# A change to a kernel

A Trainium2 kernel in Tile for eight cores. Each change is traced through the code before it is run; then its result is given, and at the end why.

## The inputs

From the reference program:

~~~python
D_MODEL = 1024
BATCH = 1
SEQ = 512
DEPTH = 1
HEAD_DIM = 64
RMS_EPS = 1e-6
DSWA_PATTERNS = ((128, 1), (512, 4), (2048, 16))
DSWA_HEADS_PER_GROUP = 4
DSWA_HEADS = len(DSWA_PATTERNS) * DSWA_HEADS_PER_GROUP
DSWA_BLOCK = 128
A_WIDTH = DSWA_HEADS * HEAD_DIM
GLA_HEADS = 4
GLA_DK = D_MODEL // 2 // GLA_HEADS
GLA_DV = D_MODEL // GLA_HEADS
GLA_GATE_RANK = 16
GLA_TAU = 16.0
GLA_CHUNK = 64
DSA_HEADS = 12
IDX_HEADS = 8
IDX_DIM = 64
IDX_TOPK = 256
DSA_QBLOCK = 128
REL_BUCKETS = 32
REL_MAX_DIST = 2048
N_BIAS_HEADS = DSWA_HEADS + DSA_HEADS
D_FF = -(-8 * D_MODEL // (3 * 256)) * 256
PLE_DIM = 256
_IN_WIDTHS = (
    A_WIDTH, A_WIDTH, A_WIDTH,
    GLA_HEADS * GLA_DK, GLA_HEADS * GLA_DK,
    GLA_HEADS * GLA_DV, GLA_HEADS * GLA_DV, GLA_GATE_RANK,
    DSA_HEADS * HEAD_DIM, HEAD_DIM, HEAD_DIM,
    IDX_HEADS * IDX_DIM, IDX_DIM, IDX_HEADS,
)
N_IN = sum(_IN_WIDTHS)
kernel_name = "hybrid_dswa_gla_dsa_gated_block"
_drawn_inputs = setup_float32
def setup_float32(seed: int = 0) -> dict:
    key = jax.random.key(0)
    ks = iter(jax.random.split(key, 32))
    def nrm(shape, scale):
        return jax.random.normal(next(ks), shape, jnp.float32) * scale
    def gain(shape):
        return 1.0 + nrm(shape, 0.05)
    D = D_MODEL
    return {
        "x": nrm((BATCH, SEQ, D), 1.0),
        "p": nrm((DEPTH, BATCH, SEQ, PLE_DIM), 1.0),
        "rel_bias": nrm((REL_BUCKETS, N_BIAS_HEADS), 0.2),
        "norm_mix": gain((DEPTH, D)),
        "w_in": nrm((DEPTH, D, N_IN), D ** -0.5),
        "qn_a": gain((DEPTH, HEAD_DIM)),
        "kn_a": gain((DEPTH, HEAD_DIM)),
        "qn_c": gain((DEPTH, HEAD_DIM)),
        "kn_c": gain((DEPTH, HEAD_DIM)),
        "w_alpha2": nrm((DEPTH, GLA_GATE_RANK, GLA_HEADS * GLA_DK), GLA_GATE_RANK ** -0.5),
        "b_alpha": nrm((DEPTH, GLA_HEADS * GLA_DK), 0.1),
        "gla_norm": gain((DEPTH, GLA_DV)),
        "w_out_a": nrm((DEPTH, DSWA_HEADS_PER_GROUP * HEAD_DIM, D), (DSWA_HEADS_PER_GROUP * HEAD_DIM) ** -0.5),
        "w_out_b": nrm((DEPTH, GLA_HEADS * GLA_DV, D), (GLA_HEADS * GLA_DV) ** -0.5),
        "w_out_c": nrm((DEPTH, DSA_HEADS * HEAD_DIM, D), (DSA_HEADS * HEAD_DIM) ** -0.5),
        "w_gate": nrm((DEPTH, D, 3 * D), D ** -0.5),
        "b_gate": nrm((DEPTH, 3 * D), 0.1),
        "w_o": nrm((DEPTH, D, D), D ** -0.5),
        "norm_ffn": gain((DEPTH, D)),
        "w_ffn_gate": nrm((DEPTH, D, D_FF), D ** -0.5),
        "w_ffn_up": nrm((DEPTH, D, D_FF), D ** -0.5),
        "w_ffn_down": nrm((DEPTH, D_FF, D), D_FF ** -0.5),
        "norm_ple": gain((DEPTH, D)),
        "w_ple_gate": nrm((DEPTH, D, D), D ** -0.5),
        "w_ple_proj": nrm((DEPTH, PLE_DIM, D), PLE_DIM ** -0.5),
    }
def setup_float32(seed=0):
    import zlib
    import numpy as np
    out = dict(_drawn_inputs(seed))
    spreads = {}
    factors = {'qn_a': 8.0,
     'kn_a': 8.0,
     'qn_c': 8.0,
     'kn_c': 8.0,
     'b_alpha': 3.862,
     'gla_norm': 3.583,
     'b_gate': 4.271,
     'norm_ple': 22.812,
     'rel_bias': 4.822}
    for name, (base, spread) in spreads.items():
        noise = np.random.default_rng([zlib.crc32(name.encode()), seed]).standard_normal(out[name].shape)
        drawn = base * np.exp(spread * noise) if base else spread * noise
        out[name] = __import__('jax').numpy.asarray(drawn.astype(out[name].dtype))
    for name, factor in factors.items():
        out[name] = (out[name] * factor).astype(out[name].dtype)
    return out
def setup_inputs():
    return {k: jnp.asarray(v).astype(jnp.bfloat16) for k, v in setup_float32(0).items()}
~~~

## The kernel

This version passes the check below. Parts that the changes do not touch are left out, as marked.

~~~python
import math
import ml_dtypes
import numpy as np
import concourse.bass as bass
from concourse import mybir
BF = mybir.dt.bfloat16
F32 = mybir.dt.float32
AF = mybir.ActivationFunctionType
ALU = mybir.AluOpType
AX = mybir.AxisListType
NEG = -1e30
GROUPS = [list(range(8))]
# ... lines 13 to 20 left out
TC0 = 0
TC1 = 1022
TC2 = 1278
TCC = 1534
TW = 2112
# ... lines 26 to 34 left out
def _onehot_tables():
# ... lines 36 to 39 left out
    cc = _onehot(d, d >= 0)
    return g0, g12, cc
def kernel(tc, ins, outs):
    nc = tc.nc
    out = outs[0]
    V, S, P, T, Y = nc.vector, nc.scalar, nc.gpsimd, nc.tensor, nc.sync
# ... lines 46 to 54 left out
    pid = Y.partition_id()
    hh = (pid >> 1).with_bounds(min_val=0, max_val=3)
    pp = (pid & 1).with_bounds(min_val=0, max_val=1)
    gpid = P.partition_id()
    gpp = (gpid & 1).with_bounds(min_val=0, max_val=1)
    x_d = ins["x"][0]
    w_in = ins["w_in"][0]
    import contextlib
    with contextlib.ExitStack() as es:
        W = es.enter_context(tc.tile_pool(name="w", bufs=1))
        R8 = es.enter_context(tc.tile_pool(name="r8", bufs=8))
        R = es.enter_context(tc.tile_pool(name="r", bufs=2))
        PS = es.enter_context(tc.tile_pool(name="ps", bufs=6, space=bass.MemoryType.PSUM))
        PT = es.enter_context(tc.tile_pool(name="pt", bufs=2, space=bass.MemoryType.PSUM))
        DR = es.enter_context(tc.tile_pool(name="dr", bufs=1, space=bass.MemoryType.DRAM))
        groups = [("wc", "wple"), ("wob", "mrD"), ("uG", "fT"), ("acc", "LC"), ("wab", "wo", "oAll"), ("wg", "wfd"),
                  ("oh", "rG"), ("tabs", "nA"), ("uTR", "wf"), ("biasC", "mF"), ("xgf", "work", "zf0"), ("bpack", "rsbA"), ("junk", "hT"),
                  ("uo", "zf2", "prs"), ("ika", "zf1", "h2"), ("xo", "qkA"), ("biasA", "mG"), ("kva", "oR"), ("iqn", "oB"), ("iqs", "vA")]
        TAGS = {n: "s%d" % i for i, g in enumerate(groups) for n in g}
        B1 = {"qin", "kin", "kend", "vB", "kendT", "attT", "sqo", "yg0", "yg1", "yg2", "GT", "sqf", "fo", "sqe", "eo", "oT"}
        B2 = set()
        def wt(shape, name, dt=BF):
            return W.tile(shape, dt, name=name, tag=TAGS.get(name, name))
        def at(shape, name, dt=BF):
            if name in B1:
                return R8.tile(shape, dt, name=name, tag="b1")
            if name in B2:
                return R.tile(shape, dt, name=name, tag="rst")
            return W.tile(shape, dt, name=name, tag=TAGS.get(name, name))
        def ps(name="ps"):
            return PS.tile([128, 512], F32, name=name, tag="ps")
        def pst(name="pst"):
            return PT.tile([128, 1024], BF, name=name, tag="pt")
        dma_log = []
        def wdma(out, in_):
            d = Y.dma_start(out=out, in_=in_)
            size = 1
            for n in out.shape:
                size *= n
            dma_log.append((d, size))
            ahead = 0
            for e, sz in reversed(dma_log[:-1]):
                ahead += sz
                if ahead >= 4 * 65536 * 2:
                    tc.add_manual_dep(d.ins, e.ins.name, mybir.DependencyInfo(mybir.DependencyClass.Sync, mybir.DependencyReason.DATA), reason="bounded queue")
                    break
        xo = wt([64, 1024], "xo")
        Y.dma_start(out=xo[:], in_=x_d[bass.ds(pid * 64, 64), :])
        cst = wt([128, 384], "cst")
        S.dma_start(out=cst[:], in_=c_cst[:, :])
        idb, jb, gm = cst[:, 0:128], cst[:, 128:256], cst[:, 256:384]
        gcol = wt([128, 3, 8], "gcol")
# ... lines 107 to 114 stand in the diff
        for hf in range(2):
            Y.dma_start(out=cm[64 * hf:64 * hf + 64, :], in_=bass.AP(c_cm, 448 - 64 * pid + 256 * hf, [[1, 64], [1, 256]]))
        oh = wt([33, TW], "oh")
        Y.dma_start(out=oh[:, TC0:TC1], in_=c_g0[:, bass.ds(2 - 2 * pp, 1022)])
        Y.dma_start(out=oh[:, TC1:TCC], in_=c_g12[:, :])
        Y.dma_start(out=oh[:, TCC:TW], in_=c_cc[:, bass.ds(448 - 64 * pid, 578)])
        rb = wt([33, 16], "rb")
        V.memset(rb[:], 0.0)
        V.memset(rb[32:33, :], 1.0)
        Y.dma_start(out=rb[0:32, 0:3], in_=ins["rel_bias"][:, 0:12].rearrange("b (g h) -> b g h", h=4)[:, :, bass.ds(hh, 1)].rearrange("b g o -> b (g o)"))
        Y.dma_start(out=rb[0:32, 3:15], in_=ins["rel_bias"][:, 12:24])
        colb = wt([128, 16], "colb")
        V.memset(colb[:], 0.0)
        def col(src, off, dst_p, c, dims, n):
# ... lines 129 to 140 stand in the diff
        wb = wab[:, 0:4096].rearrange("p (j k n) -> p j k n", j=4, k=8)
        wa = wab[:, 4096:8704].rearrange("p (k t s) -> p k t s", k=8, t=9)
        for j, off in enumerate([hh * 128 + 2304, hh * 128 + 2816, hh * 256 + pp * 128 + 3328, hh * 256 + pp * 128 + 4352]):
# ... lines 144 to 170 stand in the diff
        P.memset(onesf[:], 1.0)
        mhalf = wt([128, 1], "mhalf", F32)
        P.memset(mhalf[:], -0.5)
        scm = wt([128, 512], "scm")
        P.memset(scm[:], 1.0)
        P.memset(scm[:, 0::64], 0.0)
        iif = wt([128, 64], "iif", F32)
        P.tensor_copy(iif[0:64, :], idb[0:64, 0:64])
        P.tensor_copy(iif[64:128, :], idb[64:128, 64:128])
        iib = wt([128, 2, 128], "iib")
        P.memset(iib[:], 0.0)
        jj = wt([64, 128], "jj", F32)
# ... lines 183 to 186 left out
        colf = wt([128, 16], "colf", F32)
        V.tensor_copy(colf[:], colb[:])
        V.tensor_scalar(out=colf[:, 0:1], in0=colb[:, 0:1], scalar1=0.125, scalar2=None, op0=ALU.mult)
        V.tensor_scalar(out=colf[:, 2:3], in0=colb[:, 2:3], scalar1=0.125, scalar2=None, op0=ALU.mult)
        V.tensor_scalar(out=colf[:, 5:6], in0=colb[:, 5:6], scalar1=0.5, scalar2=None, op0=ALU.mult)
        V.tensor_scalar(out=colf[:, 7:10], in0=colb[:, 7:10], scalar1=0.5, scalar2=None, op0=ALU.mult)
        def rsqrt(out_ap, in_ap, n, scale, parts):
            tmp = R.tile([128, 16], F32, name="rsm", tag="rsm")
            V.tensor_scalar(out=tmp[0:parts, 0:n], in0=in_ap, scalar1=scale, scalar2=EPS, op0=ALU.mult, op1=ALU.add)
            P.tensor_tensor(out=out_ap, in0=tmp[0:parts, 0:n], in1=mhalf[0:parts, :].to_broadcast([parts, n]), op=ALU.pow)
        def row_bcast(rs, n, name):
            dg = R.tile([64, 4, 64], F32, name="dg_" + name, tag="dg")
            V.tensor_tensor(out=dg[:, 0:n, :], in0=iif[0:64, :].unsqueeze(1).to_broadcast([64, n, 64]), in1=rs.unsqueeze(2).to_broadcast([64, n, 64]), op=ALU.mult)
            pb = ps("pbc_" + name)
            T.matmul(pb[:, 0:64 * n], onesf[:], dg[:, 0:n, :], start=True, stop=True)
            return pb
# ... lines 203 to 205 left out
        xgf = at([128, 8, 64], "xgf", F32)
        uo = at([128, 8, 2, 64], "uo")
# ... lines 208 to 213 left out
        junk = at([64, 1024], "junk")
# ... lines 215 to 231 left out
        V.tensor_tensor(out=ikf[:], in0=pki[:, 0:64], in1=rsbI[:], op=ALU.mult)
        mI = at([128, 2, 64], "mI")
        V.tensor_copy(mI[:, 0, :], ikf[:])
        V.tensor_tensor(out=mI[:, 1, :], in0=ikf[:], in1=mI[:, 0, :], op=ALU.subtract)
        xgn = xgf[:, :, ::-1]
        uo1 = at([128, 8, 64], "uo1")
        V.tensor_tensor(out=uo1[:], in0=xgn, in1=rsbI[:].unsqueeze(1).to_broadcast([128, 8, 64]), op=ALU.mult)
# ... lines 239 to 243 left out
        ika = at([128, 8, 2, 64], "ika")
        uG = at([128, 8, 8, 64], "uG")
        alT = at([16, 8, 64], "alT")
        with tc.collective(replica_groups=GROUPS, shared_outs=[ika[:], uG[:], alT[:]], sems=3) as cc:
            sems = cc.sems
            incs = [cc.remote_dma_broadcast_einops(ika[:].rearrange("p r s c -> p r (s c)"), mI[:].rearrange("p s c -> p (s c)"), remote_sem=sems[0], repeat="R p f -> S p R f"),
                    cc.remote_dma_broadcast_einops(uG[:].rearrange("p r k c -> p r (k c)"), uo1[:].rearrange("p k c -> p (k c)"), remote_sem=sems[1], repeat="R p f -> S p R f"),
                    cc.remote_dma_broadcast_einops(alT[:], alo[:], remote_sem=sems[2], repeat="R p f -> S p R f")]
            for i, t_ in enumerate([ika, uG, alT]):
                cc.wait_inc(sems[i], incs[i], acquire=[t_[:]])
# ... lines 254 to 256 left out
        iqn = at([128, 2, 256], "iqn")
        S.copy(iqn[:, 0, :], pq[:, 0:256])
        V.tensor_tensor(out=iqn[:, 1, :], in0=pq[:, 0:256], in1=iqn[:, 0, :], op=ALU.subtract)
        iqs = at([128, 4, 2, 64], "iqs")
# ... lines 261 to 264 left out
        for k in range(8):
            for s in range(2):
                for e in range(2):
                    T.matmul(pw[64 * e:64 * e + 64, 0:8], uo[:, k, s, :], wc[:, k, 1472:1480], start=(k == 0 and s == 0), stop=(k == 7 and s == 1))
        iws = at([128, 4], "iws", F32)
        for e in range(2):
            V.tensor_copy(iws[64 * e:64 * e + 64, :], pw[64 * e:64 * e + 64, 0:8].rearrange("p (t e) -> p t e", e=2)[:, :, e])
        prr = ps("prr")
        T.matmul(prr[:, 0:1], jj[:], rso[:], start=True, stop=True)
        rsr = at([128, 2], "rsr", F32)
        V.tensor_copy(rsr[:, 0:1], prr[:, 0:1])
        V.scalar_tensor_tensor(out=rsr[:, 1:2], in0=rsr[:, 0:1], scalar=1.0 / 64, in1=rsr[:, 0:1], op0=ALU.mult, op1=ALU.mult)
        pk = ps("pk")
# ... lines 278 to 283 stand in the diff
        T.matmul(pss[0:64, 0:1], sqk[:], ones[0:64, 0:1], start=True, stop=True)
        rs2 = at([64, 1], "rs2", F32)
        V.scalar_tensor_tensor(out=rs2[:], in0=rso[:], scalar=1.0 / 64, in1=rso[:], op0=ALU.mult, op1=ALU.mult)
        rsk = at([64, 1], "rsk", F32)
        rsqrt(rsk[:], pss[0:64, 0:1], 1, rs2[:, 0:1], 64)
        V.tensor_tensor(out=rsk[:], in0=rsk[:], in1=rso[:], op=ALU.mult)
        kg = at([64, 64], "kg", F32)
        S.activation(kg[:], pk[0:64, 0:64], AF.Copy, scale=colf[0:64, 1:2])
        V.tensor_tensor(out=mk[:, 64:128], in0=pk[0:64, 64:128], in1=rsbI[0:64, :], op=ALU.mult)
        pb = row_bcast(rsk[:], 1, "k")
        V.tensor_tensor(out=mk[:, 0:64], in0=pb[0:64, 0:64], in1=kg[:], op=ALU.mult)
        kva = at([64, 8, 128], "kva")
        with tc.collective(replica_groups=GROUPS, shared_outs=[kva[:]], sems=1) as cc:
# ... lines 297 to 318 stand in the diff
        with tc.high_priority():
            cur = score[:]
            for r in range(16):
                V.max(vals[:, 8 * r + 1:8 * r + 9], cur)
                if r < 15:
                    nxt = work[:, r % 2, :]
                    V.match_replace(out=nxt, in_to_replace=vals[:, 8 * r + 1:8 * r + 9], in_values=cur, imm_value=-3e38)
# ... lines 326 to 328 left out
            S.copy(oth[64:128, :], vals[0:64, :])
# ... lines 330 to 334 left out
            V.tensor_scalar(out=selm[:], in0=score[:], scalar1=thr[:, 0:1], scalar2=NEG, op0=ALU.is_lt, op1=ALU.mult)
        tabs = at([16, TW], "tabs")
        for j in range(5):
            pb = ps("pb")
            n = min(512, TW - 512 * j)
            T.matmul(pb[0:16, 0:n], rb[:], oh[:, 512 * j:512 * j + n], start=True, stop=True)
            S.copy(tabs[:, 512 * j:512 * j + n], pb[0:16, 0:n])
        tabd = DR.tile([16, TW], BF, name="tabd")
        Y.dma_start(out=tabd[:], in_=tabs[:])
        td = tabd[:]
        def tab_ap(off, dims):
            return bass.AP(td.tensor, off + td.offset, dims)
# ... lines 347 to 357 stand in the diff
            V.tensor_copy(uT[:, k:k + 2, :].rearrange("p k (r c) -> p k r c", r=8), uG[:, :, k:k + 2, :].rearrange("p r k c -> p k r c"))
        uR = uTR[:, :, 512:768].rearrange("p k (f t) -> p k f t", f=2)
        P.tensor_copy(uR, uT.rearrange("p k (t f) -> p k f t", f=4)[:, :, bass.ds(gpp * 2, 2), :])
        def proj_all(dst, lhs):
            for k in range(8):
                T.matmul(dst, lhs(k), uG[:, :, k, :], start=(k == 0), stop=(k == 7))
        bpack = at([128, 5, 512], "bpack", F32)
        pz = ps("pz")
        T.matmul(pz[:], wa2[:], alT[:].rearrange("p r c -> p (r c)"), start=True, stop=True)
        zab = bpack[:, 0, :]
        S.activation(zab, pz[:], AF.Abs, bias=colf[:, 6:7])
        zmn = bpack[:, 1, :]
# ... lines 370 to 376 stand in the diff
        S.activation(ep, bcum, AF.Exp, scale=1.0 / 16)
        en = bpack[:, 4, :]
        S.activation(en, bcum, AF.Exp, scale=-1.0 / 16)
        pbq = ps("pbq")
        proj_all(pbq[:], lambda k: wb[:, 0, k, :])
        qin = at([128, 512], "qin")
        V.scalar_tensor_tensor(out=qin[:], in0=pbq[:], scalar=128 ** -0.5, in1=ep, op0=ALU.mult, op1=ALU.mult)
        pbk = ps("pbk")
        proj_all(pbk[:], lambda k: wb[:, 1, k, :])
# ... lines 386 to 392 stand in the diff
            for k in range(8):
                T.matmul(pv[:, a * 128:(a + 1) * 128], uT[:, k, a * 128:(a + 1) * 128], wb[:, 2, k, :], start=(k == 0), stop=(k == 7))
        S.copy(vB[:], pv[:].rearrange("p (a d) -> p a d", a=4))
        pr = ps("pbr")
        proj_all(pr[:], lambda k: wb[:, 3, k, :])
        th = bpack[:, 2, :]
# ... lines 399 to 404 stand in the diff
        sqq = at([128, 384], "sqq")
        S.activation(sqq[:], pcq[:, 0:384], AF.Square)
        pss = ps("pssq")
        for t in range(6):
            for e in range(2):
                sl = slice(64 * e, 64 * e + 64)
                T.matmul(pss[sl, t:t + 1], sqq[sl, t * 64:(t + 1) * 64], ones[sl, 0:1], start=True, stop=True)
        rsq = at([128, 6], "rsq", F32)
        rsqrt(rsq[:], pss[:, 0:6], 6, rsr[:, 1:2], 128)
        V.tensor_scalar(out=rsq[:], in0=rsq[:], scalar1=rsr[:, 0:1], scalar2=None, op0=ALU.mult)
        qT2 = at([64, 6, 2, 64], "qT2")
        for e in range(2):
            sl = slice(64 * e, 64 * e + 64)
            S.activation(qT2[:, :, e, :], pcq[sl, 0:384].rearrange("p (t q) -> p t q", t=6), AF.Copy, scale=colf[sl, 0:1])
        vC = at([128, 4, 64], "vC")
        pt = pst("pt_v")
        for a in range(8):
            pb_ = 64 * (a % 2)
            T.transpose(pt[pb_:pb_ + 64, (a // 2) * 64:(a // 2) * 64 + 64], kva[:, a, 64:128], idb[0:64, 0:64])
        S.copy(vC[:], pt[:, 0:256].rearrange("p (a d) -> p a d", a=4))
        kT = kva[:, :, 0:64]
        LC = at([128, 6, 512], "LC", F32)
        for t in range(6):
            pl = ps("plC")
# ... lines 429 to 461 stand in the diff
        wpp, wpg = wple[:, 0:2, :], wple[:, 2:10, :]
        kendT = at([128, 4, 128], "kendT")
        pt = pst("pt_ke")
        for a in range(4):
            T.transpose(pt[:, a * 128:(a + 1) * 128], kend[:, 2 * a:2 * a + 2, :], idb[:])
        S.copy(kendT[:], pt[:, 0:512].rearrange("p (a d) -> p a d", a=4))
        patt = ps("patt")
        for a in range(4):
            T.matmul(patt[:, a * 128:(a + 1) * 128], kin[:, a * 128:(a + 1) * 128], qin[:, a * 128:(a + 1) * 128], start=True, stop=True)
        attT = at([128, 4, 128], "attT")
        V.tensor_tensor(out=attT[:], in0=patt[:].rearrange("p (a d) -> p a d", a=4), in1=gm[:].unsqueeze(1).to_broadcast([128, 4, 128]), op=ALU.mult)
# ... lines 473 to 479 left out
        for n in range(1, 7):
            a, b = n // 2, n % 2
            V.scalar_tensor_tensor(out=stf[:, n, :], in0=stf[:, n - 1, :], scalar=ep[:, 64 * n + 63:64 * n + 64], in1=pkv[b][:, a * 128:(a + 1) * 128], op0=ALU.mult, op1=ALU.add)
        S.copy(stb[:], stf)
        ptq, ptk = pst("pt_aq"), pst("pt_ak")
        for r in range(2):
            T.transpose(ptq[:, r * 128:(r + 1) * 128], nA[:, 5 * r:5 * r + 2, :], jb[:])
            for i, n, m_ in ((1, 2, jb), (2, 3, idb), (3, 4, idb)):
                T.transpose(ptq[64:128, 256 * i + r * 128:256 * i + 128 + r * 128], nA[:, 5 * r + n, :], m_[:])
        for a in range(4):
            T.transpose(ptk[0:64, a * 128:(a + 1) * 128], nA[:, 10 + a, :], idb[:])
        qkA = at([128, 1024], "qkA")
        qkB = at([64, 512], "qkB")
        S.activation(qkA[:, 0:256], ptq[:, 0:256], AF.Copy, scale=colf[:, 2:3])
# ... lines 494 to 506 stand in the diff
            for b in range(2):
                n = 2 * a + b
                if n >= 1:
                    T.matmul(poT[:, n * 64:(n + 1) * 64], stb[:, n - 1, :], qin[:, n * 64:(n + 1) * 64], start=False, stop=(b == 1))
        mB = at([128, 8, 66], "mB")
        P.memset(mB[:, :, 64:66], 0.0)
        V.scalar_tensor_tensor(out=mB[:, :, 0:64], in0=poT[:].rearrange("p (s c) -> p s c", s=8), scalar=colf[:, 5:6], in1=sr.rearrange("p (s c) -> p s c", s=8), op0=ALU.mult, op1=ALU.mult)
        sqo = at([128, 512], "sqo")
        S.activation(sqo[:], poT[:], AF.Square)
# ... lines 516 to 519 left out
        V.tensor_tensor(out=mB[0:64, :, 65], in0=pss[0:64, 0:8], in1=mB[0:64, :, 64], op=ALU.subtract)
        rB = at([128, 8, 66], "rB")
        with tc.collective(replica_groups=GROUPS, shared_outs=[rB[:]], sems=1) as cc:
# ... lines 523 to 607 stand in the diff
        oC = at([128, 6, 64], "oC")
        nmC = at([128, 6], "nmC", F32)
        lC = at([128, 6], "lC", F32)
        for g in range(2):
            poC = ps("poC")
            for t in range(3 * g, 3 * g + 3):
                V.tensor_tensor_reduce(out=LC[:, t, :], in0=LC[:, t, :], in1=pm[:], scale=-1.0, scalar=3e38, op0=ALU.add, op1=ALU.min, accum_out=nmC[:, t:t + 1])
                pC = R.tile([128, 512], BF, name="pCe", tag="pAe")
                S.activation(pC[:], LC[:, t, :], AF.Exp, bias=nmC[:, t:t + 1], scale=-1.0, accum_out=lC[:, t:t + 1])
                pt = pst("pt_pC")
                for j in range(4):
                    T.transpose(pt[:, j * 128:(j + 1) * 128], pC[:, j * 128:(j + 1) * 128], idb[:])
                pTC = R.tile([128, 512], BF, name="pTC", tag="pTA")
                V.tensor_copy(pTC[:], pt[:, 0:512])
                for j in range(4):
                    T.matmul(poC[:, (t % 3) * 64:(t % 3) * 64 + 64], pTC[:, j * 128:(j + 1) * 128], vC[:, j, :], start=(j == 0), stop=(j == 3))
            gs = slice(3 * g, 3 * g + 3)
            lr = at([128, 3], "lr%d" % g, F32)
            V.reciprocal(lr[:], lC[:, gs])
            oCr = at([128, 3, 64], "oCr%d" % g)
            V.tensor_tensor(out=oCr[:], in0=poC[:, 0:192].rearrange("p (t d) -> p t d", t=3), in1=lr[:].unsqueeze(2).to_broadcast([128, 3, 64]), op=ALU.mult)
            pt = pst("pt_oC")
            for t in range(3):
                T.transpose(pt[0:64, t * 128:(t + 1) * 128], oCr[:, t, :], idb[:])
# ... lines 632 to 637 stand in the diff
            V.tensor_tensor(out=GT[:, 4 * h:4 * h + 4], in0=GAB[:, 4 * h:4 * h + 4], in1=ygc[:, 4 * h:4 * h + 4], op=ALU.add)
        ph = ps("ph")
        for f in range(8):
            for k in range(8):
                T.matmul(ph[:, f * 64:(f + 1) * 64], wo[:, k, f * 128:(f + 1) * 128], GT[:, k, :], start=(k == 0), stop=(k == 7))
        hT = at([128, 8, 64], "hT", F32)
        for h in range(2):
            sl = slice(4 * h, 4 * h + 4)
            V.tensor_tensor(out=hT[:, sl], in0=ph[:, 256 * h:256 * h + 256].rearrange("p (k c) -> p k c", k=4), in1=xoT[:, sl, ::-1], op=ALU.add)
        def row_stats(h_tile, nm_):
            sq = at([128, 8, 64], "sq" + nm_)
# ... lines 649 to 658 left out
        rsbA = at([128, 8, 64], "rsbA", F32)
        with tc.collective(replica_groups=GROUPS, shared_outs=[fT[0], fT[1], rsbA[:]], sems=3) as cc:
            sems = cc.sems
            incs = []
            for h in range(2):
                sl = slice(4 * h, 4 * h + 4)
                V.tensor_tensor(out=fo[:, sl], in0=hT[:, sl], in1=gcol[:, 1, sl].unsqueeze(2).to_broadcast([128, 4, 64]), op=ALU.mult)
                incs.append(cc.remote_dma_broadcast_einops(fT[h].rearrange("p s k c -> p s (k c)"), fo[:, sl].rearrange("p k c -> p (k c)"), remote_sem=sems[h], repeat="R p f -> S p R f"))
            pb = row_stats(hT, "f")
            rsm = at([128, 64], "rsmf", F32)
            V.tensor_scalar(out=rsm[:], in0=pb[:, 0:64], scalar1=0.5, scalar2=None, op0=ALU.mult)
            incs.append(cc.remote_dma_broadcast_einops(rsbA[:], rsm[:], remote_sem=sems[2], repeat="R p f -> S p R f"))
            cc.wait_inc(sems[0], incs[0], acquire=[fT[0]])
            cc.wait_inc(sems[1], incs[1], acquire=[fT[1]])
            cc.wait_inc(sems[2], incs[2], acquire=[rsbA[:]])
        rsv = rsbA[:].rearrange("p s c -> p (s c)")
        mF = at([128, 3, 512], "mF")
# ... lines 676 to 697 left out
        h2 = at([128, 8, 64], "h2", F32)
        with tc.collective(replica_groups=GROUPS, shared_outs=[rD[:, 0], rD[:, 1]], sems=2) as cc:
            sems = cc.sems
            incs = []
            for h in range(2):
# ... lines 703 to 711 left out
                incs.append(cc.remote_dma_broadcast_einops(rD[:, h], mD[:, h].rearrange("p s k c -> p s (k c)"), remote_sem=sems[h], rearrange="R p S f -> S p R f"))
            for h in range(2):
                cc.wait_inc(sems[h], incs[h], acquire=[rD[:, h]])
# ... lines 715 to 723 left out
        pt = pst("pt_p")
# ... lines 725 to 731 left out
        prs = at([128, 8, 64], "prs", F32)
# ... lines 733 to 735 left out
        V.tensor_scalar(out=rse[:], in0=pbe[:, 0:64], scalar1=0.5, scalar2=None, op0=ALU.mult)
        oR = at([64, 2, 512], "oR")
        oAll = at([64, 2, 8, 512], "oAll")
        with tc.collective(replica_groups=GROUPS, shared_outs=[oAll[:, 0], oAll[:, 1]], sems=2) as cc:
            sems = cc.sems
            incs = []
            for h in range(2):
# ... lines 743 to 753 left out
                pt = pst("pt_o")
# ... lines 755 to 757 left out
                incs.append(cc.remote_dma_broadcast_einops(oAll[:, h], oR[:, h, :], remote_sem=sems[h], repeat="R p f -> S p R f"))
            for h in range(2):
                cc.wait_inc(sems[h], incs[h], acquire=[oAll[:, h]])
        for h in range(2):
            Y.dma_start(out=out[0][:, 512 * h:512 * h + 512].rearrange("(s p) d -> p s d", p=64), in_=oAll[:, h])
~~~

## The check

Each version is built for the chip and then run in the instruction-level simulator with its race detector on. The run must end, and the outputs must be finite and agree with the reference within bounds. A version can fail by a data race, a semaphore race, a deadlock, NaN or inf, wrong values, a read of memory that it has not written, or a refusal by the build. The simulator fills memory that was never written with NaN and refuses most reads of bytes that still belong to an earlier tile. Tile gives a tile its slot at its first write; tiles of one tag take their slots in the order in which the code first writes them, while other ready work may be reordered; a deadlock over slots is found when the kernel is built. The race detector takes semaphore waits and drains, with what follows from them, as order. Queue order serves between TensorE's matmuls and transposes, except in the row-tile case below; on another engine it does not order a compute instruction's write after an earlier compute instruction's read, whatever the distance. It also counts as data races, when nothing orders them, two engines on one PSUM bank and 32-partition quadrant, reads included; two matmuls from different row tiles of one tiling mode into one bank and quadrant; and two Pool instructions in which different Q7 cores both read or both write the same 16 partitions, the cores being counted from each operand's start partition. A wait on an engine's compute instruction covers its earlier compute instructions. Most reads of SBUF or PSUM bytes last written under another tensor's name are refused, padding included.

## Change 1, to the kernel above

~~~diff
--- before.py
+++ after.py
@@ -68,8 +68,8 @@
         PT = es.enter_context(tc.tile_pool(name="pt", bufs=2, space=bass.MemoryType.PSUM))
         DR = es.enter_context(tc.tile_pool(name="dr", bufs=1, space=bass.MemoryType.DRAM))
         groups = [("wc", "wple"), ("wob", "mrD"), ("uG", "fT"), ("acc", "LC"), ("wab", "wo", "oAll"), ("wg", "wfd"),
-                  ("oh", "rG"), ("tabs", "nA"), ("uTR", "wf"), ("biasC", "mF"), ("xgf", "work", "zf0"), ("bpack", "rsbA"), ("junk", "hT"),
-                  ("uo", "zf2", "prs"), ("ika", "zf1", "h2"), ("xo", "qkA"), ("biasA", "mG"), ("kva", "oR"), ("iqn", "oB"), ("iqs", "vA")]
+                  ("oh", "mG"), ("tabs", "nA"), ("uTR", "wf"), ("biasC", "mF"), ("xgf", "work", "zf0"), ("bpack", "rsbA"), ("junk", "hT"),
+                  ("uo", "zf2", "prs"), ("ika", "zf1", "h2"), ("xo", "qkA"), ("kva", "oR"), ("iqn", "oB"), ("iqs", "vA")]
         TAGS = {n: "s%d" % i for i, g in enumerate(groups) for n in g}
         B1 = {"qin", "kin", "kend", "vB", "kendT", "attT", "sqo", "yg0", "yg1", "yg2", "GT", "sqf", "fo", "sqe", "eo", "oT"}
         B2 = set()
@@ -107,8 +107,8 @@
         S.dma_start(out=gcol[:, 0, :], in_=bass.AP(ins["norm_mix"], 0, [[1, 128], [128, 8]]))
         wc = wt([128, 8, 1480], "wc")
         wc_src = w_in[:, 5392:6872].rearrange("(k p) n -> p k n", p=128)
-        for j in range(2):
-            Y.dma_start(out=wc[:, 4 * j:4 * j + 4, 768:1480], in_=wc_src[:, 4 * j:4 * j + 4, 768:1480])
+        for c0, c1 in ((1408, 1480), (896, 1408), (768, 896)):
+            Y.dma_start(out=wc[:, :, c0:c1], in_=wc_src[:, :, c0:c1])
         wal = wt([128, 8, 16], "wal")
         Y.dma_start(out=wal[:], in_=w_in[:, 5376:5392].rearrange("(k p) n -> p k n", p=128))
         cm = wt([128, 256], "cm")
@@ -129,12 +129,6 @@
             Y.dma_start(out=colb[dst_p:dst_p + n, c:c + 1], in_=bass.AP(src, off, dims + [[1, 1]]))
         two = [[0, 2], [1, 64]]
         col(ins["b_alpha"], hh * 128, 0, 6, [[1, 128]], 128)
-        col(ins["qn_c"], 0, 0, 0, two, 128)
-        col(ins["kn_c"], 0, 0, 1, [[1, 64]], 64)
-        col(ins["qn_a"], 0, 0, 2, two, 128)
-        col(ins["kn_a"], 0, 0, 3, two, 128)
-        col(ins["gla_norm"], pp * 128, 0, 5, [[1, 128]], 128)
-        Y.dma_start(out=colb[:, 7:10], in_=bass.AP(ins["b_gate"], pid * 384, [[1, 128], [128, 3]]))
         wa2 = wt([16, 128], "wa2")
         Y.dma_start(out=wa2[:], in_=ins["w_alpha2"][0][:, bass.ds(hh * 128, 128)])
         wab = wt([128, 8704], "wab")
@@ -144,27 +138,19 @@
             wdma(wb[:, j], w_in[:, bass.ds(off, 128)].rearrange("(k p) n -> p k n", p=128))
         for k in range(0, 8, 4):
             wdma(wc[:, k:k + 4, 0:768], wc_src[:, k:k + 4, 0:768])
+        col(ins["qn_c"], 0, 0, 0, two, 128)
+        col(ins["kn_c"], 0, 0, 1, [[1, 64]], 64)
+        col(ins["qn_a"], 0, 0, 2, two, 128)
+        col(ins["kn_a"], 0, 0, 3, two, 128)
+        col(ins["gla_norm"], pp * 128, 0, 5, [[1, 128]], 128)
+        Y.dma_start(out=colb[:, 7:10], in_=bass.AP(ins["b_gate"], pid * 384, [[1, 128], [128, 3]]))
         wa_src = w_in[:, 0:2304].rearrange("(k p) (t s) -> p k t s", p=128, s=256)
         for d, t in enumerate([0, 1, 2, 5, 4, 7, 8, 3, 6]):
             wdma(wa[:, :, d, :], wa_src[:, :, t, bass.ds(hh * 64, 64)])
-        wg = wt([128, 8, 384], "wg")
-        wg_src = ins["w_gate"][0][:, bass.ds(pid * 384, 384)].rearrange("(k p) n -> p k n", p=128)
-        for k in range(0, 8, 4):
-            wdma(wg[:, k:k + 4], wg_src[:, k:k + 4])
-        Y.dma_start(out=gcol[:, 1, :], in_=bass.AP(ins["norm_ffn"], 0, [[1, 128], [128, 8]]))
-        Y.dma_start(out=gcol[:, 2, :], in_=bass.AP(ins["norm_ple"], 0, [[1, 128], [128, 8]]))
         def wload(tile_, src, kk_, step):
             v = src.rearrange("(k p) n -> p k n", p=128)
             for k in range(0, kk_, step):
                 wdma(tile_[:, k:k + step], v[:, k:k + step])
-        wob = wt([128, 8, 1024], "wob")
-        wload(wob, ins["w_out_b"][0], 8, 2)
-        woa = wt([128, 2, 1024], "woa")
-        wload(woa, ins["w_out_a"][0], 2, 2)
-        woc = wt([128, 6, 1024], "woc")
-        wload(woc, ins["w_out_c"][0], 6, 2)
-        po = wt([64, 256], "po")
-        Y.dma_start(out=po[:], in_=ins["p"][0][0][bass.ds(pid * 64, 64), :])
         ones = wt([128, 128], "ones")
         P.memset(ones[:], 1.0)
         onesf = wt([64, 128], "onesf", F32)
@@ -278,6 +264,22 @@
         proj_own(pk[0:64, 0:64], 768, 64, rev=False)
         proj_own(pk[0:64, 64:128], 832, 64, rev=False)
         mk = at([64, 128], "mk")
+        pss_ = ps("pscore")
+        acc = at([128, 2, 512], "acc", F32)
+        for t in range(4):
+            pi = ps("pidx")
+            for s in range(2):
+                T.matmul(pi[:], iqs[:, t, :, :], ika[:, :, s, :], start=(s == 0), stop=(s == 1))
+            rl = R.tile([128, 512], F32, name="rl", tag="LA")
+            S.activation(rl[:], pi[:], AF.Relu)
+            if t == 0:
+                V.tensor_scalar(out=acc[:, 0, :], in0=rl[:], scalar1=iws[:, 0:1], scalar2=None, op0=ALU.mult)
+            else:
+                V.scalar_tensor_tensor(out=acc[:, t % 2, :], in0=rl[:], scalar=iws[:, t:t + 1], in1=acc[:, (t + 1) % 2, :], op0=ALU.mult, op1=ALU.add)
+        for hf in range(2):
+            T.matmul(pss_[64 * hf:64 * hf + 64, 0:256], iif[:], acc[:, 1, 256 * hf:256 * hf + 256], start=True, stop=True)
+        score = at([128, 256], "score", F32)
+        V.tensor_tensor(out=score[:], in0=pss_[:, 0:256], in1=cm[:], op=ALU.add)
         sqk = at([64, 64], "sqk")
         S.activation(sqk[:], pk[0:64, 0:64], AF.Square)
         pss = ps("pssk")
@@ -297,22 +299,6 @@
             (sem,) = cc.sems
             inc = cc.remote_dma_broadcast_einops(kva[:], mk[:], remote_sem=sem, repeat="R p f -> S p R f")
             cc.wait_inc(sem, inc, acquire=[kva[:]])
-        pss_ = ps("pscore")
-        acc = at([128, 2, 512], "acc", F32)
-        for t in range(4):
-            pi = ps("pidx")
-            for s in range(2):
-                T.matmul(pi[:], iqs[:, t, :, :], ika[:, :, s, :], start=(s == 0), stop=(s == 1))
-            rl = R.tile([128, 512], F32, name="rl", tag="LA")
-            S.activation(rl[:], pi[:], AF.Relu)
-            if t == 0:
-                V.tensor_scalar(out=acc[:, 0, :], in0=rl[:], scalar1=iws[:, 0:1], scalar2=None, op0=ALU.mult)
-            else:
-                V.scalar_tensor_tensor(out=acc[:, t % 2, :], in0=rl[:], scalar=iws[:, t:t + 1], in1=acc[:, (t + 1) % 2, :], op0=ALU.mult, op1=ALU.add)
-        for hf in range(2):
-            T.matmul(pss_[64 * hf:64 * hf + 64, 0:256], iif[:], acc[:, 1, 256 * hf:256 * hf + 256], start=True, stop=True)
-        score = at([128, 256], "score", F32)
-        V.tensor_tensor(out=score[:], in0=pss_[:, 0:256], in1=cm[:], op=ALU.add)
         vals = at([128, 129], "vals", F32)
         V.memset(vals[:, 0:1], 3e38)
         work = at([128, 2, 256], "work", F32)
@@ -347,11 +333,6 @@
         biasC = at([128, 6, 512], "biasC")
         for e in range(2):
             Y.dma_start(out=biasC[64 * e:64 * e + 64], in_=tab_ap((3 + e) * TW + TCC, [[1, 64], [2 * TW, 6], [1, 512]]))
-        biasA = at([128, 2, 768], "biasA")
-        for r in range(2):
-            Y.dma_start(out=biasA[:, r, 0:512], in_=tab_ap(TC0 + 1 - r, [[4, 128], [1, 512]]))
-            for g in range(2):
-                Y.dma_start(out=biasA[:, r, 512 + 128 * g:640 + 128 * g], in_=tab_ap((1 + g) * TW + TC1 + 256 * g, [[1, 128], [1, 128]]))
         uTR = at([128, 8, 768], "uTR")
         uT = uTR[:, :, 0:512]
         for k in range(0, 8, 2):
@@ -370,7 +351,7 @@
         V.tensor_scalar(out=zmn, in0=pz[:], scalar1=colf[:, 6:7], scalar2=0.0, op0=ALU.add, op1=ALU.min)
         S.activation(zab, zab, AF.Exp, scale=-1.0)
         S.activation(zab, zab, AF.Ln, bias=1.0)
-        V.tensor_tensor(out=zmn, in0=zmn, in1=zab, op=ALU.subtract)
+        P.tensor_tensor(out=zmn, in0=zmn, in1=zab, op=ALU.subtract)
         bcum = bpack[:, 2, :]
         V.tensor_tensor_scan(out=bcum, data0=scm[:], data1=zmn, initial=0.0, op0=ALU.mult, op1=ALU.add)
         ep = bpack[:, 3, :]
@@ -386,7 +367,7 @@
         kin = at([128, 512], "kin")
         V.tensor_tensor(out=kin[:], in0=pbk[:], in1=en, op=ALU.mult)
         kend = at([128, 8, 64], "kend")
-        V.tensor_tensor(out=kend[:], in0=kin[:].rearrange("p (n c) -> p n c", n=8), in1=ep[:, 63::64].unsqueeze(2).to_broadcast([128, 8, 64]), op=ALU.mult)
+        P.tensor_tensor(out=kend[:], in0=kin[:].rearrange("p (n c) -> p n c", n=8), in1=ep[:, 63::64].unsqueeze(2).to_broadcast([128, 8, 64]), op=ALU.mult)
         vB = at([128, 4, 128], "vB")
         pv = ps("pbv")
         for a in range(4):
@@ -399,6 +380,42 @@
         S.activation(th, pr[:], AF.Tanh, scale=0.5)
         sr = bpack[:, 4, :]
         V.scalar_tensor_tensor(out=sr, in0=th, scalar=1.0, in1=pr[:], op0=ALU.add, op1=ALU.mult)
+        wg = wt([128, 8, 384], "wg")
+        wg_src = ins["w_gate"][0][:, bass.ds(pid * 384, 384)].rearrange("(k p) n -> p k n", p=128)
+        for k in range(0, 8, 4):
+            wdma(wg[:, k:k + 4], wg_src[:, k:k + 4])
+        Y.dma_start(out=gcol[:, 1, :], in_=bass.AP(ins["norm_ffn"], 0, [[1, 128], [128, 8]]))
+        Y.dma_start(out=gcol[:, 2, :], in_=bass.AP(ins["norm_ple"], 0, [[1, 128], [128, 8]]))
+        biasA = at([128, 2, 768], "biasA")
+        for r in range(2):
+            Y.dma_start(out=biasA[:, r, 0:512], in_=tab_ap(TC0 + 1 - r, [[4, 128], [1, 512]]))
+            for g in range(2):
+                Y.dma_start(out=biasA[:, r, 512 + 128 * g:640 + 128 * g], in_=tab_ap((1 + g) * TW + TC1 + 256 * g, [[1, 128], [1, 128]]))
+        pA = [ps("pA0"), ps("pA1")]
+        pA4 = ps("pA4")
+        for r in range(2):
+            for k in range(8):
+                T.matmul(pA[r][:, 0:448], uR[:, k, r, :], wa[:, k, 0:7, :], start=(k == 0), stop=(k == 7))
+        for a in range(4):
+            for k in range(8):
+                T.matmul(pA4[:, a * 128:(a + 1) * 128], uT[:, k, a * 128:(a + 1) * 128], wa[:, k, 7:9, :], start=(k == 0), stop=(k == 7))
+        sqA = at([128, 14, 64], "sqA")
+        pA4v = pA4[:].rearrange("p (a t d) -> p a t d", a=4, t=2)
+        for r in range(2):
+            S.activation(sqA[:, 5 * r:5 * r + 5, :], pA[r][:, 0:320].rearrange("p (t d) -> p t d", t=5), AF.Square)
+        S.activation(sqA[:, 10:14, :], pA4v[:, :, 0, :], AF.Square)
+        ssA = at([128, 14], "ssA", F32)
+        V.tensor_reduce(out=ssA[:], in_=sqA[:], axis=AX.X, op=ALU.add)
+        rA = at([128, 14], "rA", F32)
+        rsqrt(rA[:], ssA[:], 14, 1.0 / 64, 128)
+        nA = at([128, 14, 64], "nA")
+        for r in range(2):
+            V.tensor_tensor(out=nA[:, 5 * r:5 * r + 5, :], in0=pA[r][:, 0:320].rearrange("p (t d) -> p t d", t=5), in1=rA[:, 5 * r:5 * r + 5].unsqueeze(2).to_broadcast([128, 5, 64]), op=ALU.mult)
+        V.tensor_tensor(out=nA[:, 10:14, :], in0=pA4v[:, :, 0, :], in1=rA[:, 10:14].unsqueeze(2).to_broadcast([128, 4, 64]), op=ALU.mult)
+        vA = at([128, 8, 64], "vA")
+        S.copy(vA[:, 0:4, :], pA4v[:, :, 1, :])
+        for r in range(2):
+            S.copy(vA[:, 4 + 2 * r:6 + 2 * r, :], pA[r][:, 320:448].rearrange("p (t d) -> p t d", t=2))
         pcq = ps("pcq")
         for t in range(6):
             proj_own(pcq[:, t * 64:(t + 1) * 64], t * 128, 128)
@@ -429,33 +446,29 @@
             T.matmul(pl[:], qT2[:, t, :, :], kT, start=True, stop=True)
             S.activation(LC[:, t, :], pl[:], AF.Copy, scale=rsq[:, t:t + 1])
             P.tensor_tensor(out=LC[:, t, :], in0=LC[:, t, :], in1=biasC[:, t, :], op=ALU.add)
-        pA = [ps("pA0"), ps("pA1")]
-        pA4 = ps("pA4")
-        for r in range(2):
-            for k in range(8):
-                T.matmul(pA[r][:, 0:448], uR[:, k, r, :], wa[:, k, 0:7, :], start=(k == 0), stop=(k == 7))
-        for a in range(4):
-            for k in range(8):
-                T.matmul(pA4[:, a * 128:(a + 1) * 128], uT[:, k, a * 128:(a + 1) * 128], wa[:, k, 7:9, :], start=(k == 0), stop=(k == 7))
-        sqA = at([128, 14, 64], "sqA")
-        pA4v = pA4[:].rearrange("p (a t d) -> p a t d", a=4, t=2)
-        for r in range(2):
-            S.activation(sqA[:, 5 * r:5 * r + 5, :], pA[r][:, 0:320].rearrange("p (t d) -> p t d", t=5), AF.Square)
-        S.activation(sqA[:, 10:14, :], pA4v[:, :, 0, :], AF.Square)
-        ssA = at([128, 14], "ssA", F32)
-        V.tensor_reduce(out=ssA[:], in_=sqA[:], axis=AX.X, op=ALU.add)
-        rA = at([128, 14], "rA", F32)
-        rsqrt(rA[:], ssA[:], 14, 1.0 / 64, 128)
-        nA = at([128, 14, 64], "nA")
-        for r in range(2):
-            V.tensor_tensor(out=nA[:, 5 * r:5 * r + 5, :], in0=pA[r][:, 0:320].rearrange("p (t d) -> p t d", t=5), in1=rA[:, 5 * r:5 * r + 5].unsqueeze(2).to_broadcast([128, 5, 64]), op=ALU.mult)
-        V.tensor_tensor(out=nA[:, 10:14, :], in0=pA4v[:, :, 0, :], in1=rA[:, 10:14].unsqueeze(2).to_broadcast([128, 4, 64]), op=ALU.mult)
-        vA = at([128, 8, 64], "vA")
-        S.copy(vA[:, 0:4, :], pA4v[:, :, 1, :])
-        for r in range(2):
-            S.copy(vA[:, 4 + 2 * r:6 + 2 * r, :], pA[r][:, 320:448].rearrange("p (t d) -> p t d", t=2))
+        wob = wt([128, 8, 1024], "wob")
+        wload(wob, ins["w_out_b"][0], 8, 2)
+        woa = wt([128, 2, 1024], "woa")
+        wload(woa, ins["w_out_a"][0], 2, 2)
+        woc = wt([128, 6, 1024], "woc")
+        wload(woc, ins["w_out_c"][0], 6, 2)
+        po = wt([64, 256], "po")
+        Y.dma_start(out=po[:], in_=ins["p"][0][0][bass.ds(pid * 64, 64), :])
+        mG = at([128, 8, 3, 64], "mG")
+        for j in range(3):
+            pgt = ps("pgate")
+            proj_all(pgt[:], lambda k: wg[:, k, 128 * j:128 * j + 128])
+            tg = R.tile([128, 512], BF, name="tg", tag="pTA")
+            S.activation(tg[:], pgt[:], AF.Tanh, bias=colf[:, 7 + j:8 + j], scale=0.5)
+            V.tensor_scalar(out=mG[:, :, j, :], in0=tg[:].rearrange("p (s c) -> p s c", s=8), scalar1=0.5, scalar2=0.5, op0=ALU.mult, op1=ALU.add)
         wo = wt([128, 8, 1024], "wo")
         wload(wo, ins["w_o"][0], 8, 2)
+        wf = wt([128, 2, 8, 352], "wf")
+        for j, nm_ in enumerate(["w_ffn_gate", "w_ffn_up"]):
+            wload(wf[:, j], ins[nm_][0][:, bass.ds(pid * 352, 352)], 8, 4)
+        wfd = wt([128, 3, 1024], "wfd")
+        wload(wfd, ins["w_ffn_down"][0][bass.ds(pid * 352, 256), :], 2, 2)
+        wdma(wfd[0:96, 2, :], ins["w_ffn_down"][0][bass.ds(pid * 352 + 256, 96), :])
         wple = wt([128, 10, 1024], "wple")
         wload(wple, ins["w_ple_proj"][0], 2, 2)
         wload(wple[:, 2:10], ins["w_ple_gate"][0], 8, 2)
@@ -494,13 +507,6 @@
         V.tensor_scalar(out=qkA[64:128, 256:512], in0=ptq[64:128, 256:512], scalar1=colf[64:128, 2:3], scalar2=None, op0=ALU.mult)
         S.activation(qkA[64:128, 512:1024], ptq[64:128, 512:1024], AF.Copy, scale=colf[64:128, 3:4])
         V.tensor_scalar(out=qkB[:], in0=ptk[0:64, 0:512], scalar1=colf[0:64, 3:4], scalar2=None, op0=ALU.mult)
-        mG = at([128, 8, 3, 64], "mG")
-        for j in range(3):
-            pgt = ps("pgate")
-            proj_all(pgt[:], lambda k: wg[:, k, 128 * j:128 * j + 128])
-            tg = R.tile([128, 512], BF, name="tg", tag="pTA")
-            S.activation(tg[:], pgt[:], AF.Tanh, bias=colf[:, 7 + j:8 + j], scale=0.5)
-            V.tensor_scalar(out=mG[:, :, j, :], in0=tg[:].rearrange("p (s c) -> p s c", s=8), scalar1=0.5, scalar2=0.5, op0=ALU.mult, op1=ALU.add)
         poT = ps("poT")
         for a in range(4):
             T.matmul(poT[:, a * 128:(a + 1) * 128], vB[:, a, :], attT[:, a, :], start=True, stop=False)
@@ -523,85 +529,11 @@
             (sem,) = cc.sems
             inc = cc.remote_dma_broadcast_einops(rB[:], mB[:], remote_sem=sem, rearrange="R p S f -> S p R f")
             cc.wait_inc(sem, inc, acquire=[rB[:]])
-        pg12 = ps("pg12")
-        for r in range(2):
-            rs_ = slice(r * 128, r * 128 + 128)
-            T.matmul(pg12[:, r * 256:r * 256 + 128], qkA[64:128, rs_], qkA[64:128, 768 + r * 128:896 + r * 128], start=True, stop=True)
-            T.matmul(pg12[:, r * 256 + 128:r * 256 + 256], qkA[64:128, 256 + r * 128:384 + r * 128], qkA[64:128, 512 + r * 128:640 + r * 128], start=True, stop=True)
-        lA = at([128, 2], "lA", F32)
-        pAs = []
-        for r in range(2):
-            pg0 = ps("pg0")
-            T.matmul(pg0[:], qkA[0:64, r * 128:(r + 1) * 128], qkB[:], start=True, stop=True)
-            L = R.tile([128, 768], F32, name="LA", tag="LA")
-            nm = R.tile([128, 2], F32, name="nmA", tag="nmA")
-            V.tensor_tensor_reduce(out=L[:, 0:512], in0=pg0[:], in1=biasA[:, r, 0:512], scale=-1.0, scalar=3e38, op0=ALU.add, op1=ALU.min, accum_out=nm[:, 0:1])
-            V.tensor_tensor_reduce(out=L[:, 512:768], in0=pg12[:, r * 256:(r + 1) * 256], in1=biasA[:, r, 512:768], scale=-1.0, scalar=nm[:, 0:1], op0=ALU.add, op1=ALU.min, accum_out=nm[:, 1:2])
-            pA = R.tile([128, 768], BF, name="pAe", tag="pAe")
-            S.activation(pA[:], L[:], AF.Exp, bias=nm[:, 1:2], scale=-1.0, accum_out=lA[:, r:r + 1])
-            pAs.append(pA)
         rG = at([128, 8, 3, 64], "rG")
         with tc.collective(replica_groups=GROUPS, shared_outs=[rG[:]], sems=1) as cc:
             (sem,) = cc.sems
             inc = cc.remote_dma_broadcast_einops(rG[:].rearrange("p s j c -> p s (j c)"), mG[:].rearrange("p s j c -> p s (j c)"), remote_sem=sem, rearrange="R p S f -> S p R f")
             cc.wait_inc(sem, inc, acquire=[rG[:]])
-        poA = ps("poA")
-        for r in range(2):
-            pt = pst("pt_pA")
-            for j in range(6):
-                T.transpose(pt[:, j * 128:(j + 1) * 128], pAs[r][:, j * 128:(j + 1) * 128], idb[:])
-            pTA = R.tile([128, 768], BF, name="pTA", tag="pTA")
-            S.copy(pTA[:], pt[:, 0:768])
-            vi = [0, 1, 2, 3, 4 + 2 * r, 5 + 2 * r]
-            for j in range(6):
-                T.matmul(poA[:, r * 64:r * 64 + 64], pTA[:, j * 128:(j + 1) * 128], vA[:, vi[j], :], start=(j == 0), stop=(j == 5))
-        lrA = at([128, 2], "lrA", F32)
-        V.reciprocal(lrA[:], lA[:])
-        oAr = at([128, 2, 64], "oAr")
-        V.tensor_tensor(out=oAr[:], in0=poA[:, 0:128].rearrange("p (r d) -> p r d", r=2), in1=lrA[:].unsqueeze(2).to_broadcast([128, 2, 64]), op=ALU.mult)
-        ptoA = pst("pt_oA")
-        mA = at([64, 8, 2, 16], "mA")
-        for r in range(2):
-            T.transpose(ptoA[0:64, r * 128:(r + 1) * 128], oAr[:, r, :], jb[:])
-        V.tensor_copy(mA[:], ptoA[0:64, 0:256].rearrange("p (r s t) -> p s r t", r=2, s=8))
-        rcA = at([64, 8, 32], "rcA")
-        with tc.collective(replica_groups=GROUPS, shared_outs=[rcA[:]], sems=1) as cc:
-            (sem,) = cc.sems
-            inc = cc.remote_dma_broadcast_einops(rcA[:], mA[:].rearrange("p s r t -> p s (r t)"), remote_sem=sem, rearrange="R p S f -> S p R f")
-            cc.wait_inc(sem, inc, acquire=[rcA[:]])
-        wf = wt([128, 2, 8, 352], "wf")
-        for j, nm_ in enumerate(["w_ffn_gate", "w_ffn_up"]):
-            wload(wf[:, j], ins[nm_][0][:, bass.ds(pid * 352, 352)], 8, 4)
-        wfd = wt([128, 3, 1024], "wfd")
-        wload(wfd, ins["w_ffn_down"][0][bass.ds(pid * 352, 256), :], 2, 2)
-        wdma(wfd[0:96, 2, :], ins["w_ffn_down"][0][bass.ds(pid * 352 + 256, 96), :])
-        ssB = at([64, 4], "ssB", F32)
-        rBv = rB[:].rearrange("p (h e) f -> p h e f", e=2)
-        V.tensor_reduce(out=ssB[:], in_=rBv[0:64, :, :, 64:66], axis=AX.XY, op=ALU.add)
-        rsB = at([64, 4], "rsB", F32)
-        rsqrt(rsB[:], ssB[:], 4, 1.0 / 256, 64)
-        pb = row_bcast(rsB[:], 4, "B")
-        oB = at([128, 8, 64], "oB")
-        for e in range(2):
-            V.tensor_tensor(out=oB[:].rearrange("p (h e) c -> p h e c", e=2)[:, :, e, :], in0=rBv[:, :, e, 0:64], in1=pb[:, 0:256].rearrange("p (h c) -> p h c", h=4), op=ALU.mult)
-        oA = at([128, 2, 64], "oA")
-        rAv = rcA[:].rearrange("p (h e) (r t) -> p h t e r", e=2, r=2)
-        for h in range(4):
-            S.copy(oA[64 * (h % 2):64 * (h % 2) + 64, h // 2, :].rearrange("p (t e r) -> p t e r", e=2, r=2), rAv[:, h])
-        rGv = rG[:].rearrange("p s j c -> p (s j) c")
-        def y_part(j, w_, o_, kn):
-            py = ps("py%d" % j)
-            for f in range(8):
-                for k in range(kn):
-                    T.matmul(py[:, f * 64:(f + 1) * 64], w_[:, k, f * 128:(f + 1) * 128], o_[:, k, :], start=(k == 0), stop=(k == kn - 1))
-            g = at([128, 8, 64], "yg%d" % j)
-            for h in range(2):
-                V.tensor_tensor(out=g[:, 4 * h:4 * h + 4], in0=py[:, 256 * h:256 * h + 256].rearrange("p (s c) -> p s c", s=4), in1=rGv[:, 8 * j + 4 * h:8 * j + 4 * h + 4, :], op=ALU.mult)
-            return g
-        yga = y_part(0, woa, oA, 2)
-        ygb = y_part(1, wob, oB, 8)
-        GAB = at([128, 8, 64], "GAB")
-        P.tensor_tensor(out=GAB[:], in0=yga[:], in1=ygb[:], op=ALU.add)
         pm = ps("pmask")
         for hf in range(2):
             T.matmul(pm[:, 256 * hf:256 * hf + 256], iib[:, hf, :], selm[:], start=True, stop=True)
@@ -632,6 +564,74 @@
             ptv = pt[0:64, 0:384].rearrange("p (t e q) -> p t e q", t=3, e=2)
             V.tensor_copy(oC[0:64, gs, :], ptv[:, :, 0, ::-1])
             S.copy(oC[64:128, gs, :], ptv[:, :, 1, ::-1])
+        pg12 = ps("pg12")
+        for r in range(2):
+            rs_ = slice(r * 128, r * 128 + 128)
+            T.matmul(pg12[:, r * 256:r * 256 + 128], qkA[64:128, rs_], qkA[64:128, 768 + r * 128:896 + r * 128], start=True, stop=True)
+            T.matmul(pg12[:, r * 256 + 128:r * 256 + 256], qkA[64:128, 256 + r * 128:384 + r * 128], qkA[64:128, 512 + r * 128:640 + r * 128], start=True, stop=True)
+        lA = at([128, 2], "lA", F32)
+        pAs = []
+        for r in range(2):
+            pg0 = ps("pg0")
+            T.matmul(pg0[:], qkA[0:64, r * 128:(r + 1) * 128], qkB[:], start=True, stop=True)
+            L = R.tile([128, 768], F32, name="LA", tag="LA")
+            nm = R.tile([128, 2], F32, name="nmA", tag="nmA")
+            V.tensor_tensor_reduce(out=L[:, 0:512], in0=pg0[:], in1=biasA[:, r, 0:512], scale=-1.0, scalar=3e38, op0=ALU.add, op1=ALU.min, accum_out=nm[:, 0:1])
+            V.tensor_tensor_reduce(out=L[:, 512:768], in0=pg12[:, r * 256:(r + 1) * 256], in1=biasA[:, r, 512:768], scale=-1.0, scalar=nm[:, 0:1], op0=ALU.add, op1=ALU.min, accum_out=nm[:, 1:2])
+            pA = R.tile([128, 768], BF, name="pAe", tag="pAe")
+            S.activation(pA[:], L[:], AF.Exp, bias=nm[:, 1:2], scale=-1.0, accum_out=lA[:, r:r + 1])
+            pAs.append(pA)
+        poA = ps("poA")
+        for r in range(2):
+            pt = pst("pt_pA")
+            for j in range(6):
+                T.transpose(pt[:, j * 128:(j + 1) * 128], pAs[r][:, j * 128:(j + 1) * 128], idb[:])
+            pTA = R.tile([128, 768], BF, name="pTA", tag="pTA")
+            S.copy(pTA[:], pt[:, 0:768])
+            vi = [0, 1, 2, 3, 4 + 2 * r, 5 + 2 * r]
+            for j in range(6):
+                T.matmul(poA[:, r * 64:r * 64 + 64], pTA[:, j * 128:(j + 1) * 128], vA[:, vi[j], :], start=(j == 0), stop=(j == 5))
+        lrA = at([128, 2], "lrA", F32)
+        V.reciprocal(lrA[:], lA[:])
+        oAr = at([128, 2, 64], "oAr")
+        V.tensor_tensor(out=oAr[:], in0=poA[:, 0:128].rearrange("p (r d) -> p r d", r=2), in1=lrA[:].unsqueeze(2).to_broadcast([128, 2, 64]), op=ALU.mult)
+        ptoA = pst("pt_oA")
+        mA = at([64, 8, 2, 16], "mA")
+        for r in range(2):
+            T.transpose(ptoA[0:64, r * 128:(r + 1) * 128], oAr[:, r, :], jb[:])
+        V.tensor_copy(mA[:], ptoA[0:64, 0:256].rearrange("p (r s t) -> p s r t", r=2, s=8))
+        rcA = at([64, 8, 32], "rcA")
+        with tc.collective(replica_groups=GROUPS, shared_outs=[rcA[:]], sems=1) as cc:
+            (sem,) = cc.sems
+            inc = cc.remote_dma_broadcast_einops(rcA[:], mA[:].rearrange("p s r t -> p s (r t)"), remote_sem=sem, rearrange="R p S f -> S p R f")
+            cc.wait_inc(sem, inc, acquire=[rcA[:]])
+        ssB = at([64, 4], "ssB", F32)
+        rBv = rB[:].rearrange("p (h e) f -> p h e f", e=2)
+        V.tensor_reduce(out=ssB[:], in_=rBv[0:64, :, :, 64:66], axis=AX.XY, op=ALU.add)
+        rsB = at([64, 4], "rsB", F32)
+        rsqrt(rsB[:], ssB[:], 4, 1.0 / 256, 64)
+        pb = row_bcast(rsB[:], 4, "B")
+        oB = at([128, 8, 64], "oB")
+        for e in range(2):
+            V.tensor_tensor(out=oB[:].rearrange("p (h e) c -> p h e c", e=2)[:, :, e, :], in0=rBv[:, :, e, 0:64], in1=pb[:, 0:256].rearrange("p (h c) -> p h c", h=4), op=ALU.mult)
+        oA = at([128, 2, 64], "oA")
+        rAv = rcA[:].rearrange("p (h e) (r t) -> p h t e r", e=2, r=2)
+        for h in range(4):
+            S.copy(oA[64 * (h % 2):64 * (h % 2) + 64, h // 2, :].rearrange("p (t e r) -> p t e r", e=2, r=2), rAv[:, h])
+        rGv = rG[:].rearrange("p s j c -> p (s j) c")
+        def y_part(j, w_, o_, kn):
+            py = ps("py%d" % j)
+            for f in range(8):
+                for k in range(kn):
+                    T.matmul(py[:, f * 64:(f + 1) * 64], w_[:, k, f * 128:(f + 1) * 128], o_[:, k, :], start=(k == 0), stop=(k == kn - 1))
+            g = at([128, 8, 64], "yg%d" % j)
+            for h in range(2):
+                V.tensor_tensor(out=g[:, 4 * h:4 * h + 4], in0=py[:, 256 * h:256 * h + 256].rearrange("p (s c) -> p s c", s=4), in1=rGv[:, 8 * j + 4 * h:8 * j + 4 * h + 4, :], op=ALU.mult)
+            return g
+        yga = y_part(0, woa, oA, 2)
+        ygb = y_part(1, wob, oB, 8)
+        GAB = at([128, 8, 64], "GAB")
+        P.tensor_tensor(out=GAB[:], in0=yga[:], in1=ygb[:], op=ALU.add)
         ygc = y_part(2, woc, oC, 6)
         GT = at([128, 8, 64], "GT")
         for h in range(2):
~~~

### Trace

1. The hunks, in order.
 - `groups`: `mG` joins `oh`; `rG` and `biasA` each get their own tag.
 - `wc`: columns 768:1480 load in three column pieces instead of two k halves.
 - `colb`: six loads move below the `wb` and `wc` loads.
 - `wg`, `gcol[:, 1]`, `gcol[:, 2]`, `wob`, `woa`, `woc` and `po` loads move down.
 - The scoring block (`acc`, `score`) moves above `sqk` and the `kva` collective.
 - `biasA` loads move down.
 - Two `V.tensor_tensor` (on `zmn`, `kend`) become `P.tensor_tensor`.
 - The `pA` block moves above `pcq`.
 - `mG`, `wf` and `wfd` move up.
 - Branch A's softmax, `rcA`, `oB` and `yg0`/`yg1` move below branch C.

2. Do the `wc` pieces cover the columns? 1408:1480 is 72 wide, 896:1408 is 512, 768:896 is 128: together 712 = 1480-768, for all 8 k. Columns 0:768 come in the later `wdma`. No hole remains.

3. Is any moved load read too early? `V.tensor_copy(colf[:], colb[:])` stands after all six `col` writes, and `colb` was memset. Printed reads of `gcol[:, 1, sl]` sit in the `fo` loop, far below. `wg` precedes `proj_all(pgt...)`; `wob`, `woa`, `woc` precede `y_part`. No printed line reads `po`; its readers are among left-out lines. Names hold too: `wload` is defined before every use, and rebinding `pA` comes after `pA[r]` was last used for `vA`.

4. Tag `oh`/`mG`. `oh` is 2112*2 = 4224 bytes, `mG` 8*3*64*2 = 3072. The last read of `oh` is the fifth `tabs` matmul, whose result feeds `tabd`; `mG` is first written much later. Each j writes `mG[:, :, j, :]`, so j = 0, 1, 2 fill it before the send to `rG`. `rG` receives 8 blocks of 192, the whole tile. Closed.

5. Other single-slot tags, as a possible cycle. `wo` waits for `wab`, last read by the `pA4` matmuls, now above. `wf` waits for `uTR`, whose matmul readers `pv`, `pA`, `pA4` are above. `wfd` waits for `wg`, read by three `pgate` trips above it. `wple` waits for `wc`, last read by `pcq`. `nA` waits for `tabs`, read by the `tabd` DMA; `biasA` reads `tabd`, not `tabs`. `vA` waits for `iqs`, read by `pidx`. `LC` waits for `acc`, read by `pscore`. Every wait points backward in code order, also through the sync queue.

6. PSUM slots, six of tag `ps`. Early: `pk` stays live through four `pidx` and `pscore`; with pk, pidx0..3, pscore that is six, and each `pidx` is released by its Relu. `pssk` then reuses the first `pidx` slot. `pA0`, `pA1`, `pA4` are held together while `rsqrt` runs, which needs no bank. In branch C, `pm` plus two `poC` is three. `poT` is released by `mB` and `sqo`. No request depends on a later tile.

7. Rings of two. `pAe` tag: six `pCe`, then two `pAe`; both `pAs` remain live with no later user before their transposes. `pTA`, in the printed lines: three `tg`, six `pTC`, two `pTA`, each consumed in its trip. `LA`: four `rl`, two `LA`. `pt`: ptq, ptk are read before `pt_pC` needs both back. `b1`: qin, kin, kend, vB, kendT, attT, sqo, yg0 fill eight; yg1 needs one of these released, and even `qin` is last read by `poT`, above it. Order in `b1` is unchanged.

8. Pool operands. The subtract uses `bpack` rows 0 and 1, SBUF fp32, 128 partitions. `kend` reads `kin` (bf16) and `ep[:, 63::64]` (8 fp32 values broadcast by 64), all SBUF. The Trainium skill's GPSIMD page forbids PSUM; none is used. Start partition is 0, so core k keeps 16k..16k+15 and no cores cross between these two instructions. Readers `V.tensor_tensor_scan` and the `T.transpose` of `kend` are on other engines and get Tile waits.

9. Collectives. `kva` follows the score; `rB`, `rG`, `rcA` are awaited in one order on all cores. Each `shared_outs` tile is acquired before its reads.

10. Space. Old: max(4224, 3072) + 3072 = 7296. New: 4224 + 3072 + 3072 = 10368, so 3072 bytes more per partition. The printed large tags come to about 180 KB with rings, small tiles and left-out ones add perhaps 30 KB, against roughly 208 KiB usable by the Trainium skill's SBUF page. The total cannot be formed from printed lines; this remains open.

11. Forecast: no fault follows from the printed lines. The riskiest new access is `mG` written over `oh`, closed by the finished `tabs` matmuls. The residual risks are a build refusal for space, then a slot deadlock.

Verdict before the run: it passes the check (chance of passing: 79 in 100).

### Result

The version passed the check.

## Why change 1 passed

A near version deadlocked:

~~~text
concourse.bass_interp.DeadlockException: Deadlock detected!
Tile mG_891 (needed by I-903, InstTensorScalarPtr from kernel.py::463) is waiting for a slot of tag 's16' of pool 'w' (bufs=1); all of that tag's slots are held by biasA_646.
Tile tg_925 (needed by I-926, InstActivation from kernel.py::462) is waiting for a slot of tag 'pTA' of pool 'r' (bufs=2); all of that tag's slots are held by tg_901, tg_913.
Tile pt_pC_1075 (needed by I-1076, InstMatmult from kernel.py::551) is waiting for a slot of tag 'pt' of pool 'pt' (bufs=2); all of that tag's slots are held by pt_pC_1047, pt_pC_1061.
[cut]
~~~

From that version to this one:

~~~diff
--- before.py
+++ after.py
@@ -69,6 +69,6 @@
         DR = es.enter_context(tc.tile_pool(name="dr", bufs=1, space=bass.MemoryType.DRAM))
         groups = [("wc", "wple"), ("wob", "mrD"), ("uG", "fT"), ("acc", "LC"), ("wab", "wo", "oAll"), ("wg", "wfd"),
-                  ("oh", "rG"), ("tabs", "nA"), ("uTR", "wf"), ("biasC", "mF"), ("xgf", "work", "zf0"), ("bpack", "rsbA"), ("junk", "hT"),
-                  ("uo", "zf2", "prs"), ("ika", "zf1", "h2"), ("xo", "qkA"), ("biasA", "mG"), ("kva", "oR"), ("iqn", "oB"), ("iqs", "vA")]
+                  ("oh", "mG"), ("tabs", "nA"), ("uTR", "wf"), ("biasC", "mF"), ("xgf", "work", "zf0"), ("bpack", "rsbA"), ("junk", "hT"),
+                  ("uo", "zf2", "prs"), ("ika", "zf1", "h2"), ("xo", "qkA"), ("kva", "oR"), ("iqn", "oB"), ("iqs", "vA")]
         TAGS = {n: "s%d" % i for i, g in enumerate(groups) for n in g}
         B1 = {"qin", "kin", "kend", "vB", "kendT", "attT", "sqo", "yg0", "yg1", "yg2", "GT", "sqf", "fo", "sqe", "eo", "oT"}
~~~

The version holds because the tags follow the new order. The kernel above already writes `mG` before branch A's softmax; the change puts branch C between the two. That softmax is the last reader of `biasA`, through `in1=biasA[:, r, 0:512]` and `in1=biasA[:, r, 512:768]`.

In the near version the groups still held `("biasA", "mG")` in a pool with `bufs=1`. `mG`'s first write then waited for `biasA` to be released. Tiles of a tag take their slots in code order, and so do the `tg`, `pTC` and `pTA` tiles of tag `pTA`. The message shows this: `mG` waits on `biasA_646`; a third `tg` waits on `tg_901, tg_913`, which only the `mG` writes release; a `pt_pC` tile waits on two earlier ones, whose `pTC` copies take slots of tag `pTA` behind that `tg`. The first write of `poC` reads `pTC`, and `pg12` and `pg0` come after `poC` in tag `ps`, so they are never written and `biasA` never gets its last read. In the kernel above no `pTC` or `poC` stood between `mG` and that read, so the shared tag did no harm there.

Here `("oh", "mG")` makes `mG` wait only for the `tabs` matmuls, which come well before it, and `biasA` and `rG` own their slots. The deciding rule, that tags are granted in code order and that Tile reports a slot cycle while building, comes from the check's text and the message. The deadlocked version gives no program for the chip.

The trace in hindsight. The forecast was right. Steps 4 and 5 decided it: `oh`'s last read precedes `mG`, and the other shared tags point backward. Neither says that leaving `mG` on `biasA`'s tag would have closed a cycle, so the central hazard was closed without being named.

Step 5's "`wc`, last read by `pcq`" holds: the `pw` matmuls that feed `iws` also read `wc`, but earlier. Step 10's numbers recount: 7296 before, 10368 after, 3072 more. Its "perhaps 30 KB" is a guess resting on left-out lines; the pass settles that the space suffices. Step 3 leaves `po`'s readers to left-out lines, and the pass settles that too.

To carry over. When a kernel's blocks are reordered, recheck each pair of tiles sharing a single-slot tag: the earlier tile's last read must not depend on ring slots queued behind the later tile's first write.
